# A change to a kernel

A Trainium2 kernel in Tile. Each change is traced through the code before it is run; then its result is given, and at the end why.

## The inputs

From the reference program:

~~~python
D_MODEL = 1024
BATCH = 1
SEQ = 256
DEPTH = 1
GRID_W = 64
CTX_LEN = 256
HEAD_DIM = 64
N_Q_HEADS = 8
N_KV_HEADS = 2
Q_GROUP = N_Q_HEADS // N_KV_HEADS
ATT_Q_W = N_Q_HEADS * HEAD_DIM
ATT_KV_W = N_KV_HEADS * HEAD_DIM
Q_BLOCK = 128
ROPE_THETA = 10000.0
ROPE_AXIS_DIM = HEAD_DIM // 2
HY_W = D_MODEL // 4
HY_ORDER = 2
HY_SHORT = 3
HY_BANDS = 16
HY_EMB = 2 * HY_BANDS + 1
HY_FFN = 64
HY_DECAY_TARGET = 1e-2
HY_DECAY_SHORT_PCT = 0.3
HY_DECAY_LONG_PCT = 1.5
FN_GROUPS = 4
FN_GROUP_W = D_MODEL // 16
FN_W = FN_GROUPS * FN_GROUP_W
MIX_W = ATT_Q_W + HY_W + FN_W
N_BRANCH = 3
OFF_Q = 0
OFF_K = OFF_Q + ATT_Q_W
OFF_V = OFF_K + ATT_KV_W
OFF_HY = OFF_V + ATT_KV_W
OFF_FN = OFF_HY + (HY_ORDER + 1) * HY_W
OFF_GATE = OFF_FN + FN_W
IN_W = OFF_GATE + N_BRANCH * D_MODEL
N_EXPERTS = 16
EXPERT_FF = 2 * D_MODEL
CAPACITY_FACTOR = 2
EPS = 1e-6
DEPTH_2 = 2
PLE_DIM = 256
D_MIX = D_MODEL
MLA_HEADS = 8
MLA_NOPE = 64
MLA_ROPE = 32
MLA_V = 64
Q_LORA = 256
KV_LORA = 128
def setup_inputs(seed=0):
    out = dict(first_inputs(seed))
    for name, value in second_inputs(seed + 1).items():
        if name != "x":
            out[name + "_2"] = value
    return out
def setup_inputs(seed=0):
    import zlib
    import numpy as np
    out = dict(_drawn_inputs(seed))
    spreads = {}
    factors = {'norm1_g': 5.089,
     'norm2_g': 5.782,
     'q_gain': 8.0,
     'k_gain': 8.0,
     'hy_short_b': 6.568,
     'hy_f_b1': 5.246,
     'hy_f_b2': 4.217,
     'hy_f_freq': 8.0,
     'q_norm_2': 7.341,
     'kv_norm_2': 3.752,
     'group_out_norm_2': 3.273}
    for name, (base, spread) in spreads.items():
        noise = np.random.default_rng([zlib.crc32(name.encode()), seed]).standard_normal(out[name].shape)
        drawn = base * np.exp(spread * noise) if base else spread * noise
        out[name] = jnp.asarray(drawn.astype(out[name].dtype))
    for name, factor in factors.items():
        out[name] = (out[name] * factor).astype(out[name].dtype)
    return out
~~~

## The kernel

This version passes the check below. Parts that the changes do not touch are left out, as marked.

~~~python
import math
from contextlib import ExitStack, nullcontext
import numpy as np
import concourse.bass as bass
import concourse.tile as tile
from concourse import mybir
from concourse._compat import with_exitstack
from concourse.masks import make_identity
F32 = mybir.dt.float32
F32R = mybir.dt.float32r
I32 = mybir.dt.int32
AF = mybir.ActivationFunctionType
OP = mybir.AluOpType
AX = mybir.AxisListType
PSUM = bass.MemoryType.PSUM
D = 1024
S = 256
KD = D // 128
EPS = 1e-6
NE = 16
# ... lines 21 to 28 left out
def _constants():
# ... lines 30 to 32 left out
    inv = 10000.0 ** (-np.arange(0, 32, 2, dtype=f64) / 32)
    ang = np.concatenate([(t // 64)[:, None] * inv, (t % 64)[:, None] * inv], axis=1)
# ... lines 35 to 53 left out
    frn = fr.copy()
    frn[:, 0] = nyq
    c["k_dft"] = np.concatenate([fr, fi, fi0[:, :128], frn[:, :128]], axis=1)
    gr, gi = 2.0 * fr.T / 512, 2.0 * fi0.T / 512
    gr[0] = 1.0 / 512
    gi[0] = nyq / 512
    c["k_idft"] = np.concatenate([gr, gi], axis=0)
    w = np.arange(64, dtype=f64)
    aw = 2.0 * math.pi * np.mod(np.outer(w, w), 64) / 64
    bd = np.zeros((128, 256))
    for g in range(2):
        bd[64 * g:64 * g + 64, 64 * g:64 * g + 64] = np.cos(aw)
        bd[64 * g:64 * g + 64, 128 + 64 * g:128 + 64 * g + 64] = np.sin(aw)
    c["k_bd"] = bd
    an = 2.0 * math.pi * np.mod(np.outer(t, t), 256) / 256
    c["k_cs"] = np.concatenate([np.cos(an) / 128, -np.sin(an) / 128], axis=1)
    d = t[:, None] - t[None, :]
    c["k_caus"] = np.where(d >= 0, 0.0, NEG)
    n = ((d >= 0) & (d <= 128)).astype(f64)
    n += (d >= 0) & (np.mod(d, 4) == 0) & (d <= 512)
    n += (d >= 0) & (np.mod(d, 16) == 0) & (d <= 2048)
    c["k_lnn"] = np.where(n > 0, 8.0 * np.log(np.maximum(n, 1.0)), NEG)
    inv_m = 10000.0 ** (-np.arange(0, 32, 2, dtype=f64) / 32)
    inv_d = 10000.0 ** (-np.arange(0, 64, 2, dtype=f64) / 64)
    c["k_inv"] = np.concatenate([inv_m, inv_d])[None, :]
    return {k: np.ascontiguousarray(v, dtype=np.float32) for k, v in c.items()}
def _split_2pi():
    rest, parts = 2.0 * math.pi, []
    for _ in range(3):
        e = math.floor(math.log2(rest))
        q = 2.0 ** (e - 10)
        p = math.floor(rest / q) * q
        parts.append(p)
        rest -= p
    parts.append(rest)
    return parts
class Builder:
    def __init__(self, ctx, tc, A, out, dbg=None, upto=99):
        self.ctx, self.tc, self.nc, self.A, self.out = ctx, tc, tc.nc, A, out
        self.dbg = dbg or (lambda *a: None)
        self.upto = upto
    def bcast_rows(self, ap_row, n):
        return bass.AP(tensor=ap_row.tensor, offset=ap_row.offset, ap=[[0, 128], [1, n]])
    def ring_tile(self):
        self.nload += 1
        n = self.nload % self.nring
        return self.ring[:, 2048 * n:2048 * n + 2048]
# ... lines 101 to 107 stand in the diff
                self.round = list(self.eslots)
            pool, tag, n, size = self.round.pop(0)
# ... lines 110 to 116 stand in the diff
            if opened:
                (src, key), i, opened = opened, 1, None
            else:
                opened = src, key = blocks.pop(0)
                i = 0
            self.nc.sync.dma_start(t[:, :2048], src[:, i])
            yield key, i, t[:, :2048]
    def shift(self, stack, n, side=None):
        kw = {"side": side} if side else {}
        stack.enter_context(self.tc.tile_pool(name="shift", bufs=1, **kw)).tile([128, n], F32, name="shift")
    def slot(self, i, nm, dt=F32):
        return self.M.tile([128, 2048], dt, name=nm, tag="x%d" % i)
    def mark(self, name):
        self.dbg("mark:" + name, None)
    def load(self, view, src):
        t = self.ring_tile()
        n = 1
        for x in view:
            n *= x
        v = t[:, :n]
        if len(view) == 2:
            v = v.rearrange("p (a b) -> p a b", a=view[0])
        self.nc.sync.dma_start(v, src)
        return v
    def load_cols(self, w, c0, n=256):
        return self.load([KD, n], w[:, c0:c0 + n].rearrange("(k p) n -> p k n", p=128))
    def load_rows(self, w, r0):
        return self.load([2, D], w[r0:r0 + 256, :].rearrange("(a p) n -> p a n", p=128))
    def mm3(self, out, lw, rw, start, stop, skip=False):
        mm = self.nc.tensor.matmul
        mm(out, lw[0], rw[0], start=start, stop=False, skip_group_check=skip)
        mm(out, lw[0], rw[1], start=False, stop=False, skip_group_check=skip)
        mm(out, lw[1], rw[0], start=False, stop=stop, skip_group_check=skip)
    def rstd(self, pool, ss, n, width, tag="rs"):
        nc = self.nc
        r = pool.tile([128, n], F32, name=tag, tag=tag)
        nc.scalar.activation(r, ss, AF.Sqrt, bias=self.eps, scale=1.0 / width)
        nc.vector.reciprocal(r, r)
        return r
    def sumsq(self, pool, junk, src, n_out=1, tag="ss"):
        nc = self.nc
        s = pool.tile([128, 1], F32, name=tag, tag=tag)
        nc.scalar.activation(junk, src, AF.Square, accum_out=s)
        return s
    def sin_reduced(self, pool, r, x, shape, tag):
        nc = self.nc
        k = pool.tile(shape, F32, name=tag, tag=tag)
# ... lines 164 to 171 left out
    def run(self):
        nc, tc, ctx, A = self.nc, self.tc, self.ctx, self.A
        self.nload, self.nring = -1, RING_FIRST
        self.ring = ctx.enter_context(tc.tile_pool(name="ring", bufs=1)).tile([128, 2048 * RING], F32, name="wt")
        P = self.P = ctx.enter_context(tc.tile_pool(name="persist", bufs=1))
# ... lines 177 to 182 left out
        self.pw_dram = nc.dram_tensor("ple_scratch", (2, S, D), F32).ap()
        self.x1 = P.tile([128, 2, D], F32, name="x1")
        ab = self.ab = ExitStack()
        self.M = ctx.enter_context(tc.tile_pool(name="moe_in", bufs=1, side="right"))
        self.back = self.M.tile([128, 4, 256], F32, name="back")
        self.g2b = self.M.tile([128, D], F32, name="g2b")
        with ExitStack() as st:
            self.first_mixer(st)
        self.G = ctx.enter_context(tc.tile_pool(name="gains", bufs=1))
        self.pgu = ctx.enter_context(tc.tile_pool(name="c_gu", bufs=2, space=PSUM))
        self.pac = ctx.enter_context(tc.tile_pool(name="c_acc", bufs=2, space=PSUM))
        self.ptr = ctx.enter_context(tc.tile_pool(name="c_tr", bufs=2, space=PSUM))
        if self.upto >= 2:
            with ExitStack() as st:
                self.moe(st)
        ab.close()
        if self.upto < 3:
            return
        with ExitStack() as st:
            self.second(st)
    def first_mixer(self, st):
        nc, tc, A = self.nc, self.tc, self.A
        P, M, ident = self.P, self.M, self.ident
        L = st.enter_context(tc.tile_pool(name="a_long", bufs=1))
        WS = ExitStack()
        self.shift(WS, 56)
        self.ws = [(WS.enter_context(tc.tile_pool(name="a_ws", bufs=3)), 3)]
        self.nws = -1
        SX = ExitStack()
        LX = SX.enter_context(tc.tile_pool(name="a_tok", bufs=1, side="right"))
        S2 = ExitStack()
        L2 = S2.enter_context(tc.tile_pool(name="a_mid", bufs=1))
        pp = st.enter_context(tc.tile_pool(name="a_po", bufs=1, space=PSUM))
        pt = st.enter_context(tc.tile_pool(name="a_pt", bufs=2, space=PSUM))
        pm = st.enter_context(tc.tile_pool(name="a_ps", bufs=5, space=PSUM))
        T = nc.tensor.transpose
        mm = nc.tensor.matmul
        def mps(name="mm"):
            return pm.tile([128, 512], F32, name=name, tag="mm")
# ... lines 222 to 232 left out
        at = _ROWS[1]
        nc.sync.dma_start(rows[:_ROWS[0]], A["rows"])
        E = st.enter_context(ExitStack())
        E2 = E.enter_context(tc.tile_pool(name="a_ctx", bufs=1))
        EA = E.enter_context(ExitStack())
        E1 = EA.enter_context(tc.tile_pool(name="a_early", bufs=1))
# ... lines 239 to 260 left out
        g1b = self.back.rearrange("p a b -> p (a b)")
        g2b = self.g2b
        mod_ps = {}
        def mod_step(g, k):
            if k == 0:
                mod_ps[g] = mps("mod")
            ps = mod_ps[g]
            w = self.load([2048], A["w_mod"][0, k * 128:(k + 1) * 128, g * 2048:(g + 1) * 2048])
            for j in range(4):
                last = mm(ps[32 * j:32 * j + 32, :], cst[:, k].rearrange("p a b -> p (a b)"),
                          w[:, 512 * j:512 * j + 512], start=(k == 0), stop=(k == KD - 1), skip_group_check=True)
# ... lines 272 to 274 left out
        def mod_finish(g):
            ps = mod_ps[g]
            sb = L.tile([128, 512], F32, name="modsb", tag="modsb")
            nc.vector.tensor_copy(sb, ps)
# ... lines 279 to 286 left out
            if g > 0:
                j0, gb = (0, g1b) if g == 1 else (2, g2b)
                for c in range(2):
                    pb = mps()
                    mm(pb, ident[:, 32 * (j0 + c):32 * (j0 + c) + 1].to_broadcast([128, 128]), sb, start=True, stop=True)
                    nc.vector.tensor_tensor(gb[:, 512 * c:512 * c + 512], pb, gb[:, 512 * c:512 * c + 512], op=OP.add)
        def norm_T(src, dst, scaled):
            for h in range(2):
                xn = scaled(h)
                s = self.sumsq(L, xn, src[:, h])
                r = self.rstd(L, s, 1, D)
# ... lines 298 to 304 left out
        def affine(i, src, hi, lo):
            for k in range(KD):
                sc, sh = aff[:, k, i:i + 1], modc[:, k, i:i + 1]
                nc.scalar.activation(hi[:, k], src[:, k], AF.Identity, bias=sh, scale=sc)
                nc.vector.tensor_scalar(src[:, k], src[:, k], sc, sh, op0=OP.mult, op1=OP.add)
                if k % 2:
                    ks = slice(k - 1, k + 1)
# ... lines 312 to 314 left out
        norm_T(x, xT, lambda h: E1.tile([128, D], F32, name="xn", tag="xn"))
# ... lines 316 to 335 left out
        wq_raw = [self.load_cols(w_in, 256 * i) for i in range(2)]
# ... lines 337 to 343 left out
        cx = E2.tile([128, 2, D], F32, name="cx", tag="c0")
        for h in range(2):
            nc.sync.dma_start(cx[:, h], csrc[:, h])
        nc.sync.dma_start(g1b, self.bcast_rows(A["b_mod"][0, 2048:3072], D))
        nc.sync.dma_start(g2b, self.bcast_rows(A["b_mod"][0, 5120:6144], D))
# ... lines 349 to 351 left out
        for i in range(2):
            p = mps()
            mm(p[:64, :256], wl, rhs, start=True, stop=True)
# ... lines 355 to 362 left out
        for h in range(2):
            for d in range(2):
                p = mps()
                mm(p, hf[:, 1, 128 * h:128 * h + 128], w3[:, 512 * d:512 * d + 512], start=True, stop=True)
# ... lines 367 to 373 left out
        for i, (dst, tab, c0, pmi) in enumerate(((spA[:, 0], dft, 0, 0), (spA[:, 1], dft, 128, 0), (spB[:, 0], dftn, 0, 1),
                                                 (spB[:, 1], dft, 384, 1), (spD, dftn, 128, 0))):
            p = mps()
            with tc.issue_after(mod_last.ins) if i > 1 else nullcontext():
                for h in range(2):
                    mm(p, tab[:, h, c0:c0 + 128], fpm[:, h, pmi], start=(h == 0), stop=(h == 1))
# ... lines 380 to 385 left out
        for j in range(4):
            mm(p[:, j:j + 1], hsum[:, 128 * j:128 * j + 128], self.ones[:, :1], start=True, stop=True)
        hinv = L2.tile([128, 4], F32, name="hinv")
        nc.vector.reciprocal(hinv, p[:, :4])
# ... lines 390 to 401 left out
        EA.close()
        def by_k(w):
            return [self.wsplit(w[:, 4 * i:4 * i + 4], (4, 256), off=32) for i in range(2)]
        def tok_major(out, src, h, pieces):
            hs = slice(128 * h, 128 * h + 128)
            for k in range(KD):
                w2 = pieces[k // 4]
# ... lines 409 to 420 left out
        HN = st.enter_context(ExitStack())
        H1 = HN.enter_context(tc.tile_pool(name="a_heads", bufs=1))
# ... lines 423 to 453 left out
        for i in range(2):
            pieces = by_k(wq_raw[i])
            for j in range(2):
                for h in range(2):
                    hs = slice(128 * h, 128 * h + 128)
                    for k in range(4 * j, 4 * j + 4):
                        self.mm3(pq[h][:, 256 * i:256 * i + 256], (xh[:, k, hs], xl[:, k, hs]),
                                 (pieces[j][0][:, k % 4], pieces[j][1][:, k % 4]), k == 0, k == KD - 1, skip=True)
        for h in range(2):
            n = head_norm(pq[h].rearrange("p (g d) -> p g d", g=8), 8)
            o = rope(n, 8, h, 0)
            hs = slice(128 * h, 128 * h + 128)
# ... lines 466 to 475 left out
        cn = E2.tile([128, 2, D], F32, name="cn", tag="c1")
# ... lines 477 to 481 left out
        pieces = by_k(self.load_cols(w_in, 512))
        for src, isx in (((xh, xl), True), ((ch, cl), False)):
            for h in range(2):
                p = mps()
                tok_major(p[:, :256], src, h, pieces)
# ... lines 487 to 498 left out
                bs = slice(128 * b, 128 * b + 128)
# ... lines 500 to 502 left out
        HN.close()
        E.close()
        self.dbg("vv", vv)
        self.mark("hyc")
        LB = st.enter_context(ExitStack())
        B = LB.enter_context(tc.tile_pool(name="a_late", bufs=1))
        BX = SX.enter_context(tc.tile_pool(name="a_branch", bufs=1, side="right"))
# ... lines 510 to 513 left out
        for i in range(3):
            hyu = B.tile([128, 2, 258], F32, name="hyu", tag="hyu", bufs=1)
            nc.gpsimd.memset(hyu, 0.0)
            feat_major(self.load_cols(w_in, 768 + 256 * i),
# ... lines 518 to 525 left out
        feat_major(self.load_cols(w_in, 1536), lambda p: nc.scalar.activation(fu, p, AF.Copy))
        bh = BX.tile([128, KD, 256], F32R, name="bh")
        bl = BX.tile([128, KD, 256], F32R, name="bl")
        def split_to(k0, k1, src, cols_=slice(None)):
# ... lines 530 to 532 left out
        def gate(c, br):
            g_ = BX.tile([128, 2, 256], F32, name="gate", tag="gate", bufs=4)
            feat_major(self.load_cols(w_in, 1792 + 1024 * br + 256 * c),
# ... lines 536 to 539 left out
        def att_scores(n):
            h, i = divmod(n, 4)
            at_e[n] = []
            for g in range(2):
                p = mps()
                q = qs[:, 4 * g + i, 128 * h:128 * h + 128]
                mm(p, q, kh[:, g], start=True, stop=False)
                mm(p, q, kl[:, g], start=False, stop=True)
# ... lines 548 to 552 left out
                nc.scalar.activation(e, p, AF.Exp, bias=m, scale=0.125, accum_out=s)
                nc.vector.reciprocal(s, s)
                nc.vector.tensor_scalar(e, e, s, None, op0=OP.mult)
                at_e[n].append(e)
        def att_values(n):
# ... lines 558 to 567 left out
            for b in range(4):
                for g in range(2):
                    mm(po[64 * g:64 * g + 64, 128 * i:128 * i + 128], vv[:, b, g], PT[:, n % 2, b, g],
                       start=(b == 0), stop=(b == 3), skip_group_check=True)
            if i == 3:
                split_to(0, 4, po.rearrange("p (i n) -> p i n", i=4), slice(128 * h, 128 * h + 128))
        z = u[:, 0:2]
        hz = {}
        def hy_forward(o):
# ... lines 577 to 583 left out
            for f in range(2):
                p = mps()
                for ri in range(2):
                    for h in range(2):
                        c0 = 256 * ri + 128 * f
                        mm(p[:, 256 * ri:256 * ri + 256], dft[:, h, c0:c0 + 128], zt[:, h], start=(h == 0), stop=(h == 1))
# ... lines 590 to 598 left out
        def hy_inverse(o):
            zs = hz[o]
            p = mps()
            for c in range(2):
                for f in range(4):
                    mm(p[:, 256 * c:256 * c + 256], zs[:, f, 128 * c:128 * c + 128], idft[:, f], start=(f == 0), stop=(f == 3))
# ... lines 605 to 611 left out
        def fourier():
            fv = B.tile([128, 2, 2, 256], F32, name="fv", tag="t4k")
            for c in range(2):
                p = mps()
                for h in range(2):
                    mm(p[:, 256 * h:256 * h + 256], fu[:, c, 128 * h:128 * h + 128], bd, start=True, stop=True)
                nc.scalar.activation(fv[:, :, c], p.rearrange("p (h n) -> p h n", h=2), AF.Copy)
            p = mps()
            for c in range(2):
                for i in range(4):
                    h, ri = i // 2, i % 2
                    mm(p[:, 256 * c:256 * c + 256], fv[:, h, c, 128 * ri:128 * ri + 128], cs[:, h, ri], start=(i == 0), stop=(i == 3))
            split_to(6, 8, p.rearrange("p (c n) -> p c n", c=2))
        gates0 = []
        def fill_gate():
            gates0.append(gate(0, len(gates0)))
# ... lines 628 to 641 left out
        LB.close()
        S2.close()
        WS.close()
        B = st.enter_context(tc.tile_pool(name="a_router", bufs=1))
        RS = ExitStack()
        RT = RS.enter_context(tc.tile_pool(name="a_route", bufs=1))
        WS = ExitStack()
        self.ws = [(WS.enter_context(tc.tile_pool(name="a_ws2", bufs=3)), 3)]
        wb = A["w_branch"][0]
        mT = [self.slot(a, "mT%d" % a, F32R).rearrange("p (k n) -> p k n", k=KD) for a in range(2)]
        for c in range(4):
            self.mark("branch%d" % c)
            gts = gates0
            if c:
                gts = []
                for br in range(3):
                    gts.append(gate(c, br))
# ... lines 659 to 661 left out
            for g in range(2):
                src = bass.AP(tensor=wb.tensor, offset=wb.offset + g * 256 * D + 256 * c, ap=[[D, 64], [64 * D, 4], [1, 256]])
# ... lines 664 to 681 left out
        SX.close()
# ... lines 683 to 685 left out
        WX = ExitStack()
        self.ws.append((WX.enter_context(tc.tile_pool(name="a_ws3", bufs=3, side="right")), 3))
# ... lines 688 to 693 left out
        for k in range(KD):
            mm(p[:, :16], modc[:, 24 + k, 0:1].to_broadcast([128, 128]), wr[:, k], start=(k == 0), stop=(k == KD - 1))
        lgc = B.tile([128, 16], F32, name="lgc")
        nc.vector.tensor_copy(lgc, p[:, :16])
        both = B.tile([128, 2, 8], F32, name="both")
# ... lines 699 to 701 left out
        for i in range(2):
            for b in range(2):
                mm(p[64 * b:64 * b + 64, 8 * i:8 * i + 8], ident.rearrange("p (q i) -> p i q", i=2)[:, i], both[:, :, b::2],
                   start=True, stop=True, skip_group_check=True)
# ... lines 706 to 711 left out
        acc = [[mps("wo") for c in range(2)] for h in range(2)]
        def out_mms(k, h):
            hs = slice(128 * h, 128 * h + 128)
            for c in range(2):
                cs_ = slice(512 * c, 512 * c + 512)
                self.mm3(acc[h][c], (mT[0][:, k, hs], mT[1][:, k, hs]), (wo[k][0][:, cs_], wo[k][1][:, cs_]), k == 0, k == KD - 1)
        def router(h):
            hs = slice(128 * h, 128 * h + 128)
            xt = RT.tile([128, KD, 128], F32, name="xt", tag="xt", bufs=2)
            for c in range(2):
                sl = slice(512 * c, 512 * c + 512)
                t = RT.tile([128, 512], F32, name="yt", tag="yt", bufs=2)
                nc.vector.tensor_tensor(t, acc[h][c], g1b[:, sl], op=OP.mult)
# ... lines 725 to 731 left out
            junk = RT.tile([128, D], F32, name="sqj", tag="xt", bufs=2)
            nc.scalar.activation(junk, x[:, h], AF.Square, accum_out=s)
            r = rr[h] = B.tile([128, 1], F32, name="rr", tag="rr", bufs=2)
            nc.scalar.activation(r, s, AF.Sqrt, bias=self.eps, scale=1.0 / D)
            nc.vector.reciprocal(r, r)
            p = tps()
            for k in range(KD):
                mm(p[:16, :128], wra[:, k], xt[:, k], start=(k == 0), stop=(k == KD - 1))
# ... lines 740 to 748 left out
            nc.scalar.activation(affw[:, h], lg, AF.Exp, bias=m, scale=1.0, accum_out=s)
            nc.vector.reciprocal(s, s)
# ... lines 751 to 767 left out
        WX.close()
        WS.close()
        RS.close()
        first = list(self.eslots)
        self.open_wide("ring_last", WIDE_LAST, 2)
        self.ga = ExitStack()
        once = self.ga.enter_context(tc.tile_pool(name="ring_once", bufs=1, side="right"))
        self.round = first + [(once, "wp", 1, 2)] + self.eslots[len(first):]
        GA = self.ga.enter_context(tc.tile_pool(name="gather", bufs=1, side="right"))
# ... lines 777 to 805 left out
        for es in (slice(0, 4), slice(4, 16)):
# ... lines 807 to 815 left out
    def gather(self, e0, e1, ps):
        nc = self.nc
        mm = nc.tensor.matmul
        n = 32 * (e1 - e0)
        for k in range(KD):
            p = ps()[:, :n]
            a, i = divmod(k, 2)
            ks = slice(256 * a + i, 256 * a + 256, 2)
            for h in range(2):
                mm(p, self.x1[:, h, ks], self.ohr[:, h, e0:e1].rearrange("p e s -> p (e s)"), start=(h == 0), stop=(h == 1))
            dst, sc, sh = self.xg[k][:, 32 * e0:32 * e1], self.gaff[:, 0, k:k + 1], self.gaff[:, 1, k:k + 1]
            if k % 2:
                nc.scalar.activation(dst, p, AF.Identity, bias=sh, scale=sc)
            else:
                nc.vector.tensor_scalar(dst, p, sc, sh, op0=OP.mult, op1=OP.add)
    def moe(self, st):
        nc, tc, A = self.nc, self.tc, self.A
        P, M, ident = self.P, self.M, self.ident
        T = nc.tensor.transpose
        mm = nc.tensor.matmul
        xg, back = self.xg, self.back
        acc_ = [self.accps() for h in range(2)]
        acc = [[acc_[h][:, 512 * c:512 * c + 512] for c in range(2)] for h in range(2)]
        def gate_up(e):
            pga = self.gups()
            pup = self.gups()
            blocks = [(A[nm][0, e, 256 * a:256 * a + 256, :].rearrange("(p i) n -> p i n", i=2), (g, a))
                      for a in range(4) for g, nm in enumerate(("w_gate", "w_up"))]
            done = [0, 0]
            for (g, a), i, w in self.stream(blocks):
                done[g] += 1
                with self.tc.high_priority() if e == 0 and sum(done) <= 8 else nullcontext():
                    for j in range(4):
                        mm((pga, pup)[g][32 * j:32 * j + 32, :], xg[2 * a + i][:, 32 * e:32 * e + 32], w[:, 512 * j:512 * j + 512],
                           start=(done[g] == 1), stop=(done[g] == KD), skip_group_check=True)
            return pga, pup
        gu = gate_up(0)
        self.gather(4, NE, self.trps)
        W2 = ExitStack()
        ohw = W2.enter_context(tc.tile_pool(name="b_back", bufs=1)).tile([128, 2, 16, 32], F32, name="ohw")
        for h in range(2):
            nc.vector.tensor_tensor(ohw[:, h], self.oh[:, h], self.gw[:, h, :, None].to_broadcast([128, 16, 32]), op=OP.mult)
        for g in range(4):
            p = self.trps()
            for h in range(2):
                T(p[:, 128 * h:128 * h + 128], ohw[:, h, 4 * g:4 * g + 4].rearrange("p e s -> p (e s)"), ident)
            nc.scalar.activation(back[:, g], p[:, :256], AF.Copy)
        W2.close()
        self.ga.close()
        W = st.enter_context(tc.tile_pool(name="b_work", bufs=2))
        tables = self.second_tables(W)
        y4 = None
        for e in range(NE):
            g, r = divmod(e, 4)
            pga, pup = gu if e == 0 else gate_up(e)
            a = W.tile([128, 512], F32, name="a")
            silu = nc.scalar.activation(a, pga, AF.Silu)
            if e == NE - 1:
                warm = self.G.tile([128, 1], F32, name="warm")
                with tc.issue_after(silu.ins):
                    nc.scalar.activation(warm, self.eps, AF.Sqrt)
            mul = nc.vector.tensor_tensor(a, a, pup, op=OP.mult)
            if e == 2:
                with tc.issue_after(silu.ins), tc.issue_after(mul.ins):
                    tables()
            p = self.trps()
            av = a.rearrange("p (q b) -> p b q", b=4)
            for b in range(4):
                T(p[:, 128 * b:128 * b + 128], av[:, b], ident)
            aT = W.tile([128, 4, 128], F32, name="aT")
            nc.vector.tensor_copy(aT, p.rearrange("p (b n) -> p b n", b=4))
# ... lines 887 to 916 stand in the diff
                nc.vector.tensor_tensor(x2, x2, acc[h][c], op=OP.add)
                junk = W.tile([128, 512], F32, name="a")
                nc.scalar.activation(junk, x2, AF.Square, scale=D ** -0.5, accum_out=ms[:, 0, c:c + 1])
                nc.vector.tensor_tensor(hv[:, sl], x2, self.fg[:, sl], op=OP.mult)
                nc.scalar.activation(hv[:, sl], hv[:, sl], AF.Square, scale=D ** -0.5, accum_out=ms[:, 1, c:c + 1])
                nc.vector.tensor_tensor(xn[:, sl], x2, self.fgg[:, sl], op=OP.mult)
# ... lines 923 to 930 stand in the diff
            nc.vector.scalar_tensor_tensor(self.h[:, h], self.h[:, h], m[:, 3:4], self.fg, op0=OP.mult, op1=OP.mult)
        self.dbg("h0", self.h)
    def second_tables(self, W):
        nc, A, C = self.nc, self.A, self.G
        pi = W.tile([128, 2], I32, name="pi", bufs=1)
        nc.gpsimd.dma_start(pi, A["positions_2"][0].rearrange("(h p) -> p h", p=128))
        iv = W.tile([128, 48], F32, name="iv", bufs=1)
        nc.gpsimd.dma_start(iv, self.bcast_rows(A["k_inv"][0], 48))
        grow = W.tile([128, 128], F32, name="grow", bufs=1)
        nc.vector.memset(grow, 0.0)
        nc.gpsimd.dma_start(grow[:16], A["group_out_norm_2"].rearrange("l (r p) -> (l r) p", p=128))
        rows = W.tile([2, D], F32, name="grows", bufs=1)
        for i, row in enumerate((A["final_g"], A["norm_gains_2"][0, 0])):
            nc.gpsimd.dma_start(rows[i:i + 1], row.rearrange("(a n) -> a n", a=1))
        def rest():
            pf = W.tile([128, 2], F32, name="pf", bufs=1)
            nc.vector.tensor_copy(pf, pi)
            ang = W.tile([128, 2, 48], F32, name="ang", bufs=1)
            for h in range(2):
                nc.vector.tensor_scalar(ang[:, h], iv, pf[:, h:h + 1], None, op0=OP.mult)
            red = W.tile([128, 96], F32, name="cred", bufs=1)
            self.sin_reduced(W, red, ang.rearrange("p h n -> p (h n)"), [128, 96], "credk")
            hp = W.tile([128, 1], F32, name="hp", bufs=1)
            nc.vector.memset(hp, math.pi / 2)
            sn = W.tile([128, 2, 48], F32, name="sn", bufs=1)
            cn = W.tile([128, 2, 48], F32, name="cn", bufs=1)
            nc.scalar.activation(sn.rearrange("p h n -> p (h n)"), red, AF.Sin)
            nc.scalar.activation(red, red, AF.Abs)
            nc.scalar.activation(cn.rearrange("p h n -> p (h n)"), red, AF.Sin, bias=hp, scale=-1.0)
            self.rc, self.rs = {}, {}
            for nm, o, n in (("m", 0, 16), ("d", 16, 32)):
                tcs = C.tile([128, 2, 2, n], F32, name="rc" + nm)
                tsn = C.tile([128, 2, 2, n], F32, name="rs" + nm)
                for b in range(2):
                    nc.vector.tensor_copy(tcs[:, :, b], cn[:, :, o:o + n])
                    nc.vector.tensor_scalar(tsn[:, :, b], sn[:, :, o:o + n], -1.0 if b == 0 else 1.0, None, op0=OP.mult)
                self.rc[nm], self.rs[nm] = tcs, tsn
            p = self.trps()
            nc.tensor.transpose(p[:, :128], grow, self.ident)
            self.gcol = C.tile([128, 16], F32, name="gcol")
            nc.vector.tensor_copy(self.gcol, p[:, :16])
            self.eps2 = C.tile([128, 1], F32, name="eps2")
            nc.vector.memset(self.eps2, EPS * EPS)
            self.eps4 = C.tile([128, 1], F32, name="eps4")
            nc.vector.memset(self.eps4, 4.0 * EPS)
            self.fg, self.g0 = [C.tile([128, D], F32, name="gain", tag="gain", bufs=2) for _ in range(2)]
# ... lines 977 to 981 left out
            self.fgg = W.tile([128, D], F32, name="fgg", bufs=1)
            nc.vector.tensor_tensor(self.fgg, self.fg, self.g0, op=OP.mult)
        return rest
    def gain(self, row):
        t = self.G.tile([128, D], F32, name="gain", tag="gain", bufs=2)
        self.nc.gpsimd.dma_start(t, self.bcast_rows(row, D))
        return t
    def second(self, st):
        nc, tc, A = self.nc, self.tc, self.A
        self.nload, self.nring = -1, RING
        C = self.C = st.enter_context(tc.tile_pool(name="c_long", bufs=1))
        self.shift(st, 16, "right")
        self.ws = [(st.enter_context(tc.tile_pool(name="c_ws", bufs=4, side="right")), 4)]
        self.nws = -1
        self.ws.append((st.enter_context(tc.tile_pool(name="c_ws2", bufs=2, side="right")), 2))
# ... lines 997 to 999 left out
        for nm, src in (("m", "k_caus"), ("d", "k_lnn")):
# ... lines 1001 to 1013 left out
    def open_ws(self):
        self.more_ws = ExitStack()
        self.ws.append((self.more_ws.enter_context(self.tc.tile_pool(name="c_ws3", bufs=2, side="right")), 2))
    def close_ws(self):
        self.ws.pop()
        self.more_ws.close()
    def trps(self):
        return self.ptr.tile([128, 512], F32, name="tr", tag="tr")
    def accps(self):
        return self.pac.tile([128, D], F32, name="acc", tag="acc")
    def gups(self):
        return self.pgu.tile([128, 512], F32, name="gu", tag="gu")
    def wide(self):
        self.nwide += 1
        pool, tag = self.wides[self.nwide % len(self.wides)]
        return pool.tile([128, D], F32, name="nt", tag=tag, bufs=3 if tag == "nt" else 1)
    def wsplit(self, src, shape, n=D, off=0):
# ... lines 1031 to 1033 left out
        for pool, c in self.ws:
            if i < c:
                break
            i -= c
        hi = pool.tile([128, D + 64], F32R, name="wh", tag="wh")[:, off:off + n]
        lo = pool.tile([128, D + 64], F32R, name="wl", tag="wl")[:, off:off + n]
# ... lines 1040 to 1043 left out
        nc.vector.tensor_tensor(lo, src, hi.bitcast(F32), op=OP.subtract)
        return hi, lo
    def by_k(self, w):
        return [self.wsplit(w[:, 4 * i:4 * i + 4], (4, 256)) for i in range(2)]
    def tok_major(self, out, h, pieces):
        hs = slice(128 * h, 128 * h + 128)
        for k in range(KD):
            w2 = pieces[k // 4]
            self.mm3(out, (self.hh[:, k, hs], self.hl[:, k, hs]), (w2[0][:, k % 4], w2[1][:, k % 4]), k == 0, k == KD - 1, skip=True)
    def norm_rstd(self, src, junk, width, half=False):
        nc = self.nc
        s = self.G.tile([128, 1], F32, name="ns", tag="ns", bufs=4)
        nc.scalar.activation(junk, src, AF.Square, accum_out=s)
        r = self.G.tile([128, 1], F32, name="nr", tag="nr", bufs=4)
        if half:
            nc.scalar.activation(r, s, AF.Sqrt, bias=self.eps4, scale=4.0 / width)
        else:
            nc.scalar.activation(r, s, AF.Sqrt, bias=self.eps, scale=1.0 / width)
        nc.vector.reciprocal(r, r)
        return r
    def pre_norm_half(self, h, g):
        nc = self.nc
        r = self.norm_rstd(self.h[:, h], self.wide(), D)
# ... lines 1067 to 1069 left out
    def to_operand(self, h, xn, r):
        nc = self.nc
        for q in range(2):
            sl = slice(512 * q, 512 * q + 512)
# ... lines 1074 to 1078 left out
            dst = (slice(None), slice(4 * q, 4 * q + 4), slice(128 * h, 128 * h + 128))
            nc.scalar.activation(self.hh[dst], pv, AF.Copy)
            nc.vector.tensor_tensor(self.hl[dst], pv, self.hh[dst].bitcast(F32), op=OP.subtract)
    def between(self, l, n, half, nxt, gate=None, g=None):
# ... lines 1083 to 1085 left out
        def step(h, src):
# ... lines 1087 to 1090 left out
            r = self.norm_rstd(src, self.wide() if junk is None else junk, D, half)
# ... lines 1092 to 1099 left out
    def rows_linear(self, w, nk, lhs, step, tail=None):
        acc, ws = {}, {}
# ... lines 1102 to 1104 left out
            ws[k] = self.wsplit(ws["raw"][:, k % 2], None, off=32)
        def mms(k, h, cols=(0, 1)):
            if h not in acc:
                acc[h] = [self.gups(), self.gups()] if h and tail else self.accps()
            hs = slice(128 * h, 128 * h + 128)
            for c in cols:
                cs = slice(512 * c, 512 * c + 512)
                self.mm3(acc[h][c] if h and tail else acc[h][:, cs], (lhs[0][:, k, hs], lhs[1][:, k, hs]), (ws[k][0][:, cs], ws[k][1][:, cs]),
                         k == 0, k == nk - 1)
        self.nws = 7 - (nk - 8) % 8
        for k in range(nk):
            tile_k(k)
            mms(k, 0)
            if k < nk - 8:
                mms(k, 1)
        step(0, acc[0])
        self.mark("rows1")
        for cols in ((0,), (1,)) if tail else ((0, 1),):
            for k in range(nk - 8, nk):
                mms(k, 1, cols)
        if tail:
            tail(0, acc[1][0])
            tail(1, acc[1][1])
        else:
            step(1, acc[1])
    def ffn(self, l, i):
        nc, A = self.nc, self.A
        hh, hl = self.hh, self.hl
        self.mark("ffn")
        wgt, wup = A["ffn_gate_2"][l, i], A["ffn_up_2"][l, i]
        with ExitStack() as FS:
            self.shift(FS, 48)
            F = FS.enter_context(self.tc.tile_pool(name="c_act", bufs=1))
            NF = DFF // 128
            ah = F.tile([128, NF, 256], F32R, name="ah")
            al = F.tile([128, NF, 256], F32R, name="al")
            def act(p):
                self.nfs += 1
                s = self.M.tile([128, 256], F32, name="fs", tag=("back", "g2b")[self.nfs % 2])
                nc.scalar.activation(s, p[:, 0:256], AF.Silu)
                nc.vector.tensor_tensor(s, s, p[:, 256:512], op=OP.mult)
                return s
            def put(dst, src):
                nc.scalar.activation(ah[dst], src, AF.Copy)
                nc.vector.tensor_tensor(al[dst], src, ah[dst].bitcast(F32), op=OP.subtract)
            self.nws = -1
            pieces = []
# ... lines 1152 to 1158 stand in the diff
                    s = act(p)
                    p2 = self.trps()
                    for b in range(2):
# ... lines 1162 to 1167 stand in the diff
                wu = self.load_cols(wup, 256 * c)
                for b in range(2):
                    p = self.gups()
                    for gi, w in ((0, wg), (1, wu)):
                        w2 = self.wsplit(w[:, :, 128 * b:128 * b + 128], (KD, 128), off=32)
                        for k in range(KD):
                            self.mm3(p[:, 256 * gi:256 * gi + 256], (w2[0][:, k], w2[1][:, k]), (hh[:, k], hl[:, k]),
                                     k == 0, k == KD - 1, skip=True)
                    put((slice(None), 2 * c + b), act(p))
            self.mark("down")
            step = self.between(l, 4 * i + 1, True, (l, 2) if i == 0 else (l, 6))
            self.rows_linear(A["ffn_down_2"][l, i], NF, (ah, al), step)
    def embed(self, l, Q):
        nc, A = self.nc, self.A
        pp = Q.tile([128, 2, 256], F32, name="pp")
        nc.gpsimd.dma_start(pp, A["p_2"][l, 0].rearrange("(h p) d -> p h d", p=128))
        w = self.load_rows(A["w_ple_2"][l], 0)
        pT = Q.tile([128, 2, 2, 128], F32, name="pT")
        p = self.trps()
        for h in range(2):
            for k in range(2):
                nc.tensor.transpose(p[:, 256 * h + 128 * k:256 * h + 128 * k + 128], pp[:, h, 128 * k:128 * k + 128], self.ident)
        nc.scalar.activation(pT.rearrange("p h k n -> p (h k n)"), p, AF.Copy)
        t = {}
        def product(h, c):
            if c == 0:
                t[h] = self.wide()
            p = self.gups()
            for k in range(2):
                nc.tensor.matmul(p, pT[:, h, k], w[:, k, 512 * c:512 * c + 512], start=(k == 0), stop=(k == 1))
            nc.scalar.activation(t[h][:, 512 * c:512 * c + 512], p, AF.Copy)
            if c == 1:
                nc.gpsimd.dma_start(self.pw_dram[l, 128 * h:128 * h + 128, :], t[h])
        return [lambda h=h, c=c: product(h, c) for h in range(2) for c in range(2)]
    def ple(self, l):
        nc, A = self.nc, self.A
        self.mark("ple")
        def gate(h, f):
            t, pw = self.wide(), self.wide()
            nc.gpsimd.dma_start(pw, self.pw_dram[l, 128 * h:128 * h + 128, :])
            nc.scalar.activation(t, f, AF.Sigmoid)
            nc.vector.tensor_tensor(t, t, pw, op=OP.mult)
            return t, pw
        if l == 0:
            step, tail = self.between(l, 7, False, (1, 0), gate), None
        else:
            g = self.gain(A["norm_gains_2"][l, 7])
            step, tail = self.between(l, 7, False, None, gate, g), self.last_half(l, g)
        self.rows_linear(A["w_ple_gate_2"][l], KD, (self.hh, self.hl), step, tail)
    def last_half(self, l, g):
# ... lines 1218 to 1221 left out
        def tail(c, acc):
            cs = slice(512 * c, 512 * c + 512)
            sig = nc.scalar.activation(t[:, cs], acc, AF.Sigmoid)
# ... lines 1225 to 1229 left out
            with self.tc.issue_after(sig.ins):
                nc.scalar.activation(s[:, 2:3], self.eps, AF.Sqrt)
            nc.vector.tensor_tensor_reduce(fg[:, cs], t[:, cs], t[:, cs], 1.0, 0.0, OP.mult, OP.add, s[:, 1:2])
            nc.vector.tensor_tensor(s[:, 0:1], s[:, 0:1], s[:, 1:2], op=OP.add)
            nc.scalar.activation(s[:, 3:4], s[:, 0:1], AF.Sqrt, bias=self.eps, scale=1.0 / D)
            nc.vector.tensor_tensor(t[:, cs], t[:, cs], g[:, cs], op=OP.mult)
            nc.vector.reciprocal(s[:, 3:4], s[:, 3:4])
            for c in range(2):
                cs = slice(512 * c, 512 * c + 512)
# ... lines 1239 to 1253 left out
    def mixer(self, l):
        nc, A, C, ident = self.nc, self.A, self.C, self.ident
        T, mm = nc.tensor.transpose, nc.tensor.matmul
        hh, hl = self.hh, self.hl
        with ExitStack() as XS:
            self.shift(XS, 16)
            X = XS.enter_context(self.tc.tile_pool(name="c_mix", bufs=1))
# ... lines 1261 to 1264 left out
            vd = self.M.tile([128, 2, 512], F32, name="vd", tag="g2b")
            parts = [(0, 416, lambda h, a, b: z[:, h, a:b]),
# ... lines 1267 to 1269 left out
            def col_load(c, p):
                col_w[c] = self.by_k(self.load_cols(w_in, min(256 * c, NIN - 256)))
                col_p[c] = p
            def col_half(c, h):
# ... lines 1274 to 1277 left out
                for a, b, dst in parts:
# ... lines 1279 to 1301 left out
            for h in range(2):
                ss = X.tile([128, 2], F32, name="lss", tag="lss", bufs=2)
                junk = self.wide()
                for i, (a, b) in enumerate(((0, 256), (256, 384))):
                    nc.scalar.activation(junk[:, a:b], z[:, h, a:b], AF.Square, scale=(b - a) ** -0.5, accum_out=ss[:, i:i + 1])
                nc.scalar.activation(ss, ss, AF.Sqrt, bias=self.eps, scale=1.0)
                nc.vector.reciprocal(ss, ss)
# ... lines 1309 to 1314 left out
                dst = (slice(None), slice(0, 3), slice(128 * h, 128 * h + 128))
# ... lines 1316 to 1320 left out
            YS = ExitStack()
            Y = YS.enter_context(self.tc.tile_pool(name="c_mla", bufs=1, side="right"))
            qm = Y.tile([128, 8, 96], F32, name="qm")
            km = Y.tile([128, 8, 96], F32, name="km")
            vm = self.M.tile([128, 2, 8, 64], F32, name="vm", tag="back")
# ... lines 1326 to 1333 left out
            for h in range(2):
                hs = slice(128 * h, 128 * h + 128)
# ... lines 1336 to 1343 left out
                for c in range(2):
                    p = self.gups()
                    cs = slice(512 * c, 512 * c + 512)
# ... lines 1347 to 1381 left out
            def dil_heads(h):
                hs = slice(128 * h, 128 * h + 128)
# ... lines 1384 to 1398 left out
            def group_norm(h):
                hs = slice(128 * h, 128 * h + 128)
                sq = self.wide().rearrange("p (k n) -> p k n", k=8)
                p = self.trps()
                for gi in range(2):
                    ks = slice(4 * gi, 4 * gi + 4)
                    nc.scalar.activation(sq[:, ks], oT[:, ks, hs], AF.Square)
                    for t in range(4):
                        mm(p[:, 128 * gi:128 * gi + 128], self.ones, sq[:, 4 * gi + t], start=(t == 0), stop=(t == 3), skip_group_check=True)
                r = X.tile([128, 512], F32, name="or", tag="au", bufs=3)[:, :256]
                nc.scalar.activation(r, p[:, :256], AF.Sqrt, bias=self.eps, scale=1.0 / 512)
                nc.vector.reciprocal(r, r)
                for gi in range(2):
# ... lines 1412 to 1414 left out
                    dst = (slice(None), slice(4 * gi, 4 * gi + 4), hs)
# ... lines 1416 to 1428 left out
            YS.close()
            self.open_ws()
            self.mark("dil1")
            with self.tc.tile_pool(name="c_embed", bufs=1, side="right") as Q:
# ... lines 1433 to 1440 left out
    def attend(self, X, PTs, h, po, q, k, v, mask, scale, oT):
        nc, ident = self.nc, self.ident
        T, mm = nc.tensor.transpose, nc.tensor.matmul
        e = 128 * (h + 1)
        per = 512 // e
        nb = h + 1
        def group(n0):
# ... lines 1448 to 1450 left out
            for i in range(per):
                mm(p[:, e * i:e * i + e], q(n0 + i, h), k(n0 + i, e), start=True, stop=True, skip_group_check=True)
            for i in range(per):
                nc.vector.tensor_tensor_reduce(u[:, i], p[:, e * i:e * i + e], mask[:, h, :e], -scale, 3e38, OP.add, OP.min,
                                               st[:, 0, i:i + 1])
            for i in range(per):
                nc.scalar.activation(u[:, i], u[:, i], AF.Exp, bias=st[:, 0, i:i + 1], scale=-1.0, accum_out=st[:, 1, i:i + 1])
            nc.vector.reciprocal(st[:, 2, :per], st[:, 1, :per])
# ... lines 1459 to 1467 left out
            for i in range(per):
                n = n0 + i
                for b in range(nb):
                    mm(po[64 * (n % 2):64 * (n % 2) + 64, 128 * (n // 2):128 * (n // 2) + 128], v(n, b),
                       PT[:, 128 * (nb * i + b):128 * (nb * i + b) + 128], start=(b == 0), stop=(b == nb - 1), skip_group_check=True)
# ... lines 1473 to 1481 left out
    at, r0 = {}, 0
    for nm, n in (("c", 8), ("cctx", 8), ("bmod", 48), ("n1", 8), ("n2", 8), ("sw", 18), ("sb", 6), ("hb", 4)):
        at[nm] = r0
# ... lines 1485 to 1496 left out
def kernel(**inputs):
# ... lines 1498 to 1504 left out
    for name, a in given.items():
        arrays[f"in_{name}_dram"] = a
        A[name] = nc.dram_tensor(f"in_{name}_dram", a.shape, mybir.dt.from_np(a.dtype), kind="ExternalInput").ap()
    out = nc.dram_tensor("out_0_dram", (1, S, D), F32, kind="ExternalOutput").ap()
# ... lines 1509 to 1512 left out
~~~

## The check

Each version is built for the chip and then run in the instruction-level simulator with its race detector on. The run must end, and the outputs must be finite and agree with the reference within bounds. A version can fail by a data race, a semaphore race, a deadlock, NaN or inf, wrong values, a read of memory that it has not written, or a refusal by the build. The simulator fills memory that was never written with NaN and refuses most reads of bytes that still belong to an earlier tile. Tile gives a tile its slot at its first write; tiles of one tag take their slots in the order in which the code first writes them, while other ready work may be reordered; a deadlock over slots is found when the kernel is built. The race detector takes semaphore waits and drains, with what follows from them, as order. Queue order serves between TensorE's matmuls and transposes, except in the row-tile case below; on another engine it does not order a compute instruction's write after an earlier compute instruction's read, whatever the distance. It also counts as data races, when nothing orders them, two engines on one PSUM bank and 32-partition quadrant, reads included; two matmuls from different row tiles of one tiling mode into one bank and quadrant; and two Pool instructions in which different Q7 cores both read or both write the same 16 partitions, the cores being counted from each operand's start partition. A wait on an engine's compute instruction covers its earlier compute instructions. Most reads of SBUF or PSUM bytes last written under another tensor's name are refused, padding included.

## Change 1, to the kernel above

~~~diff
--- before.py
+++ after.py
@@ -101,7 +101,7 @@
     def open_wide(self, name, wide, narrow):
         pool = self.ab.enter_context(self.tc.tile_pool(name=name, bufs=1, side="right"))
         self.eslots += [(pool, "wp", wide, 2)] * wide + [(pool, "wt", narrow, 1)] * narrow
-    def stream(self, blocks):
+    def stream(self, blocks, parts=None):
         blocks, opened = list(blocks), None
         while blocks or opened:
             if not self.round:
@@ -110,7 +110,11 @@
             t = pool.tile([128, 2048 * size], F32, name=tag, tag=tag, bufs=n) if pool else self.ring[:, tag:tag + 2048 * size]
             if size == 2 and blocks:
                 src, key = blocks.pop(0)
-                self.nc.sync.dma_start(t, src.rearrange("p i n -> p (i n)"))
+                if parts and key in parts:
+                    for q in range(4):
+                        self.nc.sync.dma_start(t[:, 1024 * q:1024 * q + 1024], src[:, q // 2, 1024 * (q % 2):1024 * (q % 2) + 1024])
+                else:
+                    self.nc.sync.dma_start(t, src.rearrange("p i n -> p (i n)"))
                 for i in range(2):
                     yield key, i, t[:, 2048 * i:2048 * i + 2048]
                 continue
@@ -887,30 +891,57 @@
             pd = self.trps()
             blocks = [(A["w_down"][0, e, 512 * j:512 * j + 512, :].rearrange("(p i b) n -> p i (b n)", i=2, b=2), j) for j in range(4)]
             t = 0
-            for j, i, w in self.stream(blocks):
+            for j, i, w in self.stream(blocks, (3,) if e == NE - 1 else None):
                 for b in range(2):
                     for c in range(4):
                         mm(pd[32 * c:32 * c + 32, :256], aT[:, 2 * i + b, 32 * j:32 * j + 32],
                            w[:, 1024 * b + 256 * c:1024 * b + 256 * c + 256], start=(t == 0), stop=(t == 15), skip_group_check=True)
                     t += 1
+            if e == NE - 1:
+                break
             if r == 0:
                 y4 = W.tile([128, D], F32, name="y4", tag="y4%d" % (g % 2), bufs=1)
             for c in range(4):
                 nc.vector.tensor_tensor(y4[32 * r:32 * r + 32, 256 * c:256 * c + 256], pd[32 * c:32 * c + 32, :256],
                                         self.g2b[32 * c:32 * c + 32, 256 * c:256 * c + 256], op=OP.mult)
-            if r == 3:
+            if r == (3 if g < 3 else 2):
+                n = 32 * (r + 1)
                 for h in range(2):
                     for c in range(2):
-                        mm(acc[h][c], back[:, g, 128 * h:128 * h + 128], y4[:, 512 * c:512 * c + 512],
-                           start=(g == 0), stop=(g == 3), skip_group_check=True)
+                        mm(acc[h][c], back[:n, g, 128 * h:128 * h + 128], y4[:n, 512 * c:512 * c + 512],
+                           start=(g == 0), stop=False, skip_group_check=True)
+            if e == NE - 4:
+                late = W.tile([128, D], F32, name="y4", tag="y40", bufs=1)
+                backc, g2c, yc = [late[:, 256 * i:256 * i + 256] for i in range(3)]
+                for c in range(4):
+                    ps = slice(32 * c, 32 * c + 32)
+                    nc.vector.tensor_copy(backc[ps], back[96:128, 3])
+                    nc.vector.tensor_copy(g2c[ps], self.g2b[ps, 256 * c:256 * c + 256])
+        nc.vector.tensor_tensor(yc, pd[:, :256], g2c, op=OP.mult)
+        past = {}
+        for turn in range(2):
+            for h in range(2):
+                for cc in range(2):
+                    c = 2 * cc + (turn + h) % 2
+                    ps = slice(32 * c, 32 * c + 32)
+                    t = mm(acc[h][cc][:, 256 * (c % 2):256 * (c % 2) + 256], backc[ps, 128 * h:128 * h + 128], yc[ps],
+                           start=False, stop=True, skip_group_check=True)
+                    for p in past.values() if turn else ():
+                        tc.add_manual_dep(t.ins, p.ins.name, mybir.DependencyInfo(mybir.DependencyClass.Sync, mybir.DependencyReason.DATA), reason="bank")
+                    if not turn:
+                        past[h, cc] = t
         self.hh = self.slot(0, "hh", F32R).rearrange("p (k n) -> p k n", k=KD)
         self.hl = self.slot(1, "hl", F32R).rearrange("p (k n) -> p k n", k=KD)
         self.h = self.x1
         self.wides = [(W, "y40"), (self.M, "g2b")]
         self.nwide = -1
+        self.first = None
         for h in range(2):
             hv, xn = self.wide(), self.wide()
             ms = W.tile([128, 2, 2], F32, name="ms", bufs=2)
+            order = ExitStack()
+            if self.first:
+                order.enter_context(tc.issue_after(self.first[0].ins))
             for c in range(2):
                 sl = slice(512 * c, 512 * c + 512)
                 x2 = self.x1[:, h, sl]
@@ -923,8 +954,10 @@
             m = W.tile([128, 4], F32, name="mm", bufs=2)
             nc.vector.tensor_tensor(m[:, 0:2], ms[:, :, 0], ms[:, :, 1], op=OP.add)
             nc.vector.scalar_tensor_tensor(m[:, 2:3], m[:, 0:1], EPS, m[:, 1:2], op0=OP.mult, op1=OP.add)
-            nc.scalar.activation(m[:, 2:3], m[:, 2:3], AF.Sqrt, bias=self.eps2, scale=1.0)
-            nc.vector.reciprocal(m[:, 2:3], m[:, 2:3])
+            root = nc.scalar.activation(m[:, 2:3], m[:, 2:3], AF.Sqrt, bias=self.eps2, scale=1.0)
+            inv = nc.vector.reciprocal(m[:, 2:3], m[:, 2:3])
+            order.close()
+            self.first = self.first or (root, inv)
             self.to_operand(h, xn, m[:, 2:3])
             nc.scalar.activation(m[:, 3:4], m[:, 0:1], AF.Sqrt, bias=self.eps, scale=1.0)
             nc.vector.reciprocal(m[:, 3:4], m[:, 3:4])
@@ -1152,7 +1185,10 @@
             for h in range(2):
                 for c in range(2):
                     if h == 0:
-                        pieces.append([self.by_k(self.load_cols(w, 256 * c)) for w in (wgt, wup)])
+                        with ExitStack() as order:
+                            for i_ in self.first or ():
+                                order.enter_context(self.tc.issue_after(i_.ins))
+                            pieces.append([self.by_k(self.load_cols(w, 256 * c)) for w in (wgt, wup)])
                     p = self.gups()
                     for gi in range(2):
                         self.tok_major(p[:, 256 * gi:256 * gi + 256], h, pieces[c][gi])
@@ -1162,6 +1198,7 @@
                         nc.tensor.transpose(p2[:, 128 * b:128 * b + 128], s[:, 128 * b:128 * b + 128], self.ident)
                     put((slice(None), slice(2 * c, 2 * c + 2), slice(128 * h, 128 * h + 128)),
                         p2[:, :256].rearrange("p (b n) -> p b n", b=2))
+            self.first = None
             self.mark("ffnm")
             for c in range(2, NF // 2):
                 wg = self.load_cols(wgt, 256 * c)
~~~

### Trace

1. The hunks, in order.
- `stream` gains `parts`; a wide block whose key is in `parts` is loaded by four DMAs of 1024 columns into `t`.
- Expert loop: the last expert passes `(3,)` and breaks before its `y4` writes; group 3 is summed into `acc` at r = 2 with `n` = 96 partitions; every such matmul has `stop=False`; at e = 12 a tile `late` (tag `y40`, one slot) gets `backc` and `g2c`.
- After the loop: `yc` from `pd`, then eight 32-row matmuls into `acc[h][cc]`, with manual Sync edges from turn 1 to turn 0.
- `self.first` and `issue_after` around the h = 1 norm; `root`, `inv` are kept.
- `ffn`: the first weight splits are issued after `self.first`; then it is cleared.

2. Split load. `src` is [128, 2, 2048]. q = 0: `t[:, 0:1024]` from `src[:, 0, 0:1024]`; q = 1: `t[:, 1024:2048]` from `src[:, 0, 1024:2048]`; q = 3: `t[:, 3072:4096]` from `src[:, 1, 1024:2048]`. That equals the `p (i n)` flattening, and all 4096 columns are written. Tile attaches the waits per DMA. Callers without `parts` take the old branch.

3. Slot of tag `y40`. Groups 0 and 2 use `y40`, groups 1 and 3 use `y41`. Group 2's `y4` is last read by the matmuls at e = 11 (r = 3). `late` is first written at e = 12, after those reads in program order. `late` is last read by the eight final matmuls. The next `y40` tile is `hv = self.wide()` for h = 0 (`nwide` 0), written from `x2`, which already depends on `acc`. Could the slot form a cycle? No reader of `late` depends on `hv`, so none forms. No new tag appears, so SBUF does not grow beyond nothing.

4. Who writes before the reads. `back` is written for all g by `nc.scalar.activation(back[:, g], p[:, :256], AF.Copy)` before the loop. `backc` columns 0:256 and `g2c` columns 256:512 get all four quadrants for c = 0..3. `yc` (512:768) is written whole; columns 768:1024 of `late` are never read. Group 3's `y4` has rows 0:96 written at e = 12, 13, 14, and the matmul at r = 2 reads `y4[:96]` only. `pd` of e = 15 has all quadrants written in `:256`. `self.g2b` is read at e = 12 to 14, ahead of `xn` taking tag `g2b`. Every read has its writer.

5. Operand legality. `tensor_copy(backc[ps], back[96:128, 3])` has one SBUF input of 32 partitions starting at 96 and an output starting at 0, 32, 64 or 96, all quadrant starts. `tensor_tensor(yc, pd[:, :256], g2c)` takes one PSUM and one SBUF input, within the one-PSUM-input limit. The final matmuls take `backc[ps, ...]` and `yc[ps]` from the same start partition 32c, output at partition 0 with 128 columns, N = 256. Starts of 0/32/64/96 are the positions the Trainium skill, "TensorE: Matmul & The Clock Gate", allows for row tiles.

6. Values. Old group 3 summed over rows 0:128; rows 96:128 were expert 15, with `y4[96+s, 256c+n] = pd[32c+s, n] * g2b[., 256c+n]`. New: `yc[32c+s, n]` is that same product, and `backc[32c+s]` is `back[96+s, 3]`. Output columns: cc = 0, c = 1 gives `acc[h][0][:, 256:512]`, model columns 256:512; cc = 1, c = 2 gives `acc[h][1][:, 0:256]`, columns 512:768. Each equals 256c. For each (h, cc) the two turns give c % 2 = 0 and 1, so all eight blocks are added once. `start=False` adds where the bits are set; g = 0 wrote whole banks with `start=True`, and no later `start` touches those banks. The arithmetic matches.

7. Banks of the final matmuls. Each `acc_[h]` is [128, 1024] fp32, two banks: `acc[h][cc]` is one bank. Turn 0: (0,0) c = 0, (0,1) c = 2, (1,0) c = 1, (1,1) c = 3: four row tiles, four different banks. Turn 1: c = 1, 3, 0, 2 into the same banks in that order, so each bank receives a second row tile on all four quadrants. The Trainium skill, "PSUM — Partial Sum Buffer", states that different row tiles may not use one bank at once and that software must synchronise them. Is it done? `for p in past.values() if turn else ():` gives each turn 1 matmul a `DependencyClass.Sync` edge to all four turn 0 matmuls, which `past[h, cc] = t` filled. Within turn 1 the banks are distinct again. The direction matches the call form, later instruction first, earlier name second.

8. Neighbours on TensorE. Before turn 0, the banks were last written at e = 14 by the K = 96 matmuls, which start at partition 0 and are not 32-row tiles, so they are not a second row tile of the same tiling mode. Beyond that, turn 0 reads `yc`, which a VectorE instruction wrote after waiting on e = 15's last `pd` matmul; a wait on an engine's compute instruction covers its earlier compute instructions. Are the e = 14 `acc` matmuls earlier in the queue? Tile may reorder ready work, but they are ready once e = 14's `y4` rows land, long before e = 15's down weights; queue order against turn 0 holds through the write dependency either way. After turn 1, `tensor_tensor(x2, x2, acc[h][c])` waits on the bank's writers; for h = 0 TensorE may still write `acc[1]`, other banks.

9. Group flags. The accumulation now ends with `stop=True` on each half bank, all with `skip_group_check=True`. The same PSUM page says `last_mm` has no effect on the data. The half-bank stops change no number.

10. PSUM slots. `pd` of e = 15 is released by the single `yc` read instead of four reads; tag `tr` has two slots, and later `trps()` users in `to_operand` come after. Removing the four e = 15 multiplies removes only their waits on `pd`, `g2b` and `y41`; `yc` carries the `pd` wait.

11. Ordering edges. For h = 0 `self.first` is None. For h = 1 the ScalarE instructions in the block follow `root` of h = 0, which depends only on h = 0 data, so the edge points backward in program order. `order.close()` precedes the assignment. In `ffn` the ScalarE and VectorE split work follows `root` and `inv`; neither needs a `wh`, `wl` or ring slot, so no cycle arises. The DMAs on the sync queue get no edge. After the first `ffn`, `self.first = None` and `or ()` makes the loop empty. Lines 1031 to 1043 of `wsplit` are partly left out.

12. Weighing. Coverage, values, slots and ordering edges close. The riskiest new access is the turn 1 matmul into a bank that a different row tile wrote in turn 0; the `tc.add_manual_dep(... DependencyClass.Sync ...)` line closes it. The lesser risk is the K = 96 matmul ahead of turn 0, closed by the `yc` wait chain. The forecast is a pass.

Verdict before the run: it passes the check (chance of passing: 77 in 100).

### Result

The version failed with a data race.

~~~text
PsumBankConflict: PSUM bank conflict (core 0): PE WRITE(acc_3073) and the earlier PE WRITE(acc_3073) both use PSUM bank 2, partitions 0-31, and nothing orders them: the earlier instruction is PE instruction #3873 and engine PE is only synchronized with PE instructions through #3872. PSUM collision: two Tensor Engine matmuls from different row tiles (stationary operands at SBUF partitions 0 and 32, tiling mode 32x128) write the same PSUM bank quadrant (partitions 0-127 and 0-127) without ordering. The PE array runs different row tiles of one tiling mode concurrently; on trn2 this is NRT error 1004 (PSUM_COLLISION) at 4 or more fp32 columns per matmul and silently wrong sums at 1-2 columns.
Prior Instruction I-5916 :  PE Matmult wait:S[DVE_49]>=536 out=[dt.float32@acc_3073_set:[[1024, 128], [1, 256]]] in=[dt.float32@y4_5398_set+512:[[1024, 32], [1, 256]], dt.float32@y4_5398_set:[[1024, 32], [1, 128]]] start_tensor_calc=False stop_tensor_calc=True tile_size=(32, 128) tile_position=(0, 0) 
Current Instruction I-5920 :  PE Matmult out=[dt.float32@acc_3073_set+256:[[1024, 128], [1, 256]]] in=[dt.float32@y4_5398_set+33280:[[1024, 32], [1, 256]], dt.float32@y4_5398_set+32768:[[1024, 32], [1, 128]]] start_tensor_calc=False stop_tensor_calc=True tile_size=(32, 128) tile_position=(32, 0) 
~~~

## Trying a fix

Step 7 names this pair and rests on the Sync edge, which produced no wait. I-5916 is turn 0's c = 0 matmul, row tile (0, 0); I-5920 is turn 1's c = 1, tile (32, 0), in bank 2. I-5920 prints no wait, and PE is synchronized only through #3872, not #3873. A repair must give each bank one row tile.

~~~diff
--- before.py
+++ after.py
@@ -913,22 +913,17 @@
             if e == NE - 4:
                 late = W.tile([128, D], F32, name="y4", tag="y40", bufs=1)
-                backc, g2c, yc = [late[:, 256 * i:256 * i + 256] for i in range(3)]
+                backc, yc = late[:, :256], late[:, 256:768]
+                nc.vector.memset(yc, 0.0)
                 for c in range(4):
                     ps = slice(32 * c, 32 * c + 32)
                     nc.vector.tensor_copy(backc[ps], back[96:128, 3])
-                    nc.vector.tensor_copy(g2c[ps], self.g2b[ps, 256 * c:256 * c + 256])
-        nc.vector.tensor_tensor(yc, pd[:, :256], g2c, op=OP.mult)
-        past = {}
-        for turn in range(2):
-            for h in range(2):
-                for cc in range(2):
-                    c = 2 * cc + (turn + h) % 2
-                    ps = slice(32 * c, 32 * c + 32)
-                    t = mm(acc[h][cc][:, 256 * (c % 2):256 * (c % 2) + 256], backc[ps, 128 * h:128 * h + 128], yc[ps],
-                           start=False, stop=True, skip_group_check=True)
-                    for p in past.values() if turn else ():
-                        tc.add_manual_dep(t.ins, p.ins.name, mybir.DependencyInfo(mybir.DependencyClass.Sync, mybir.DependencyReason.DATA), reason="bank")
-                    if not turn:
-                        past[h, cc] = t
+                    nc.vector.tensor_copy(yc[ps, 256 * (c % 2):256 * (c % 2) + 256], self.g2b[ps, 256 * c:256 * c + 256])
+        for b in range(2):
+            yb = yc[:, 256 * b:256 * b + 256]
+            nc.vector.tensor_tensor(yb, pd[:, :256], yb, op=OP.mult)
+        for h in range(2):
+            for cc in range(2):
+                ps = slice(64 * cc, 64 * cc + 64)
+                mm(acc[h][cc], backc[ps, 128 * h:128 * h + 128], yc[ps], start=False, stop=True, skip_group_check=True)
         self.hh = self.slot(0, "hh", F32R).rearrange("p (k n) -> p k n", k=KD)
         self.hl = self.slot(1, "hl", F32R).rearrange("p (k n) -> p k n", k=KD)
~~~

Each bank now gets one 64-row matmul: rows 0 to 63 for cc = 0, rows 64 to 127 for cc = 1. The zeroed half of each 32-row gain keeps the other column block unchanged, so the sums match. `late` uses 768 of 1024 columns, all written before use, and no slot is added. The new risks are the 64-row form and a fault in the `issue_after` edges that this race hid. Neither outweighs the removal of the shared bank. Chance of passing: 84 in 100.

The patched version passed the check.

The run confirms that one row tile per bank ends the conflict, and no second fault appeared; the patched version was not run on a chip. The patch cures the fault without adding order. It gives up the single `yc` product, now two, and the spread of the final matmuls over four row tiles, now two. "A repair must give each bank one row tile" is too strong: an instruction of another engine that waits for turn 0, and that turn 1 waits for, could also order them.

## Why change 1 failed

The rule that decides is in the message and in the Trainium skill, "PSUM — Partial Sum Buffer", which agree: different row tiles of one tiling mode may not write one bank and quadrant at once, and software must order them. Queue order does not supply that order. The kernel before the change used all 128 rows in these matmuls, so no second row tile existed.

Why the edge produced no wait is likely that Tile leaves two TensorE instructions to queue order; the message shows only the missing wait.

This is a chip rule: an overlap at 256 columns raises error 1004. Whether this pair overlaps in time on a chip is not run.

The trace in hindsight. Step 7 found the right pair of matmuls and the right rule, then closed it on "gives each turn 1 matmul a `DependencyClass.Sync` edge to all four turn 0 matmuls". It assumed that a recorded edge becomes a semaphore wait and checked only the edge's ends, class and direction, so the closure rested on unverified builder behaviour.

The printed code gave the warning. Both `t` and `p` come from `mm = nc.tensor.matmul`, so the edge joins two instructions of one engine. Both turns read the same `backc` and `yc`, so no other engine's instruction lies between them to force a wait. The check's text says queue order does not serve across row tiles.

Step 12 repeated the error with "line closes it". Step 8's wait chain through `yc` likely matches "through #3872", and the patched version keeps the 96-row matmuls it examined.

To carry over. When a change sends matmuls from different row tiles of one tiling mode into one PSUM bank and 32-partition quadrant, do not count a manual dependency between two TensorE instructions as a wait. Look for another engine's instruction that waits for the first matmul and that the second waits for, or for a layout in which no bank and quadrant receives two row tiles of one mode without such a wait.
